# A change to a kernel

A Trainium2 kernel in raw Bass. Each change is traced through the code before it is run; then its result is given, and at the end why.

## The inputs

From the reference program:

~~~python
D_MODEL = 1024
BATCH = 1
SEQ = 256
DEPTH = 1
HEAD_DIM = D_MODEL // 8
DN_HEADS = 4
DN_DK = HEAD_DIM
DN_DV = HEAD_DIM
DN_CONV = 4
DN_CHUNK = 64
FOX_HEADS = 4
FOX_HD = HEAD_DIM
FOX_BLOCK = 128
MOE_EXPERTS = 32
MOE_TOPK = 4
MOE_FF = D_MODEL
MOE_BLOCK = 128
SWIGLU_LIMIT = 7.0
SWIGLU_ALPHA = 1.702
N_MOD = 6
RMS_EPS = 1e-6
L2_EPS = 1e-6
DN_QKV = DN_HEADS * (2 * DN_DK + DN_DV)
DN_W = DN_HEADS * DN_DV
FOX_W = FOX_HEADS * FOX_HD
IN_SIZES = (DN_QKV, DN_W, DN_HEADS, DN_HEADS, 3 * FOX_W, FOX_HEADS, D_MODEL, D_MODEL)
N_IN = sum(IN_SIZES)
kernel_name = "hybrid_deltanet_fox_moe_adaln"
_drawn_inputs = setup_inputs
def setup_inputs(seed: int = 0) -> dict:
    key = jax.random.key(seed)
    ks = jax.random.split(key, 24)
    f32 = jnp.float32
    nrm = jax.random.normal
    x = nrm(ks[0], (BATCH, SEQ, D_MODEL), f32)
    c = nrm(ks[1], (BATCH, D_MODEL), f32)
    w_ada = nrm(ks[2], (DEPTH, D_MODEL, N_MOD * D_MODEL), f32) * (0.5 * D_MODEL ** -0.5)
    b_ada = 0.02 * nrm(ks[3], (DEPTH, N_MOD * D_MODEL), f32)
    g_norm1 = 1.0 + 0.02 * nrm(ks[4], (DEPTH, D_MODEL), f32)
    w_in = nrm(ks[5], (DEPTH, D_MODEL, N_IN), f32) * D_MODEL ** -0.5
    conv_w = nrm(ks[6], (DEPTH, DN_CONV, DN_QKV), f32) * DN_CONV ** -0.5
    a_log = jnp.log(jax.random.uniform(ks[7], (DEPTH, DN_HEADS), f32, 1.0, 16.0))
    dt = jnp.exp(jax.random.uniform(ks[8], (DEPTH, DN_HEADS), f32, math.log(1e-3), math.log(1e-1)))
    dt_bias = jnp.log(jnp.expm1(dt))
    g_onorm = 1.0 + 0.02 * nrm(ks[9], (DEPTH, DN_DV), f32)
    b_fgate = jax.random.uniform(ks[10], (DEPTH, FOX_HEADS), f32, 1.0, 4.0)
    w_o_delta = nrm(ks[11], (DEPTH, DN_W, D_MODEL), f32) * DN_W ** -0.5
    w_o_fox = nrm(ks[12], (DEPTH, FOX_W, D_MODEL), f32) * FOX_W ** -0.5
    w_out = nrm(ks[13], (DEPTH, D_MODEL, D_MODEL), f32) * D_MODEL ** -0.5
    g_norm2 = 1.0 + 0.02 * nrm(ks[14], (DEPTH, D_MODEL), f32)
    w_router = nrm(ks[15], (DEPTH, D_MODEL, MOE_EXPERTS), f32) * D_MODEL ** -0.5
    b_router = 0.01 * nrm(ks[16], (DEPTH, MOE_EXPERTS), f32)
    w_gate_up = nrm(ks[17], (DEPTH, MOE_EXPERTS, D_MODEL, 2 * MOE_FF), f32) * D_MODEL ** -0.5
    b_gate_up = 0.01 * nrm(ks[18], (DEPTH, MOE_EXPERTS, 2 * MOE_FF), f32)
    w_down = nrm(ks[19], (DEPTH, MOE_EXPERTS, MOE_FF, D_MODEL), f32) * MOE_FF ** -0.5
    b_down = 0.01 * nrm(ks[20], (DEPTH, MOE_EXPERTS, D_MODEL), f32)
    g_final = 1.0 + 0.02 * nrm(ks[21], (D_MODEL,), f32)
    return {"x": x, "c": c, "w_ada": w_ada, "b_ada": b_ada, "g_norm1": g_norm1, "w_in": w_in,
            "conv_w": conv_w, "a_log": a_log, "dt_bias": dt_bias, "g_onorm": g_onorm, "b_fgate": b_fgate,
            "w_o_delta": w_o_delta, "w_o_fox": w_o_fox, "w_out": w_out, "g_norm2": g_norm2,
            "w_router": w_router, "b_router": b_router, "w_gate_up": w_gate_up, "b_gate_up": b_gate_up,
            "w_down": w_down, "b_down": b_down, "g_final": g_final}
def setup_inputs(seed=0):
    import zlib
    import numpy as np
    out = dict(_drawn_inputs(seed))
    spreads = {}
    factors = {'g_norm1': 2.874,
     'g_onorm': 4.882,
     'b_gate_up': 55.644,
     'b_down': 64.0,
     'g_final': 7.412,
     'g_norm2': 6.842,
     'b_router': 7.585}
    for name, (base, spread) in spreads.items():
        noise = np.random.default_rng([zlib.crc32(name.encode()), seed]).standard_normal(out[name].shape)
        drawn = base * np.exp(spread * noise) if base else spread * noise
        out[name] = __import__('jax').numpy.asarray(drawn.astype(out[name].dtype))
    for name, factor in factors.items():
        out[name] = (out[name] * factor).astype(out[name].dtype)
    return out
~~~

## The kernel

This version passes the check below. Parts that the changes do not touch are left out, as marked.

~~~python
from contextlib import ExitStack
import concourse.bass as bass
from concourse import mybir
F32 = mybir.dt.float32
U32 = mybir.dt.uint32
F32R = mybir.dt.float32r
ALU = mybir.AluOpType
ACT = mybir.ActivationFunctionType
AX = mybir.AxisListType
P = 128
BIG = 1e30
def mask_columns():
# ... lines 13 to 18 left out
    for pack in (kept, early):
        at, d = 0, {}
# ... lines 21 to 25 left out
def layer_kernel(nc, x, c, w_ada, b_ada, g_norm1, w_in, conv_w, a_log, dt_bias, g_onorm, b_fgate,
# ... lines 27 to 29 left out
    KD = D // P
# ... lines 31 to 35 left out
    E = w_router.shape[2]
# ... lines 37 to 44 left out
    UNIT = 2048
    NSTREAM = 8
# ... lines 47 to 55 left out
    with ExitStack() as ctx:
# ... lines 57 to 65 left out
        ps = ctx.enter_context(nc.psum_tensor("ps", [P, 8, 512], F32))
# ... lines 67 to 69 left out
        def S(name):
            if name not in sems:
                sems[name] = ctx.enter_context(nc.semaphore(name))
            return sems[name]
# ... lines 74 to 78 left out
        def arena_r(name, at, n):
            return rounded(name, ring_at + 4 * (NSTREAM * UNIT + at), n)
# ... lines 81 to 94 left out
        mod = keep(o + 128, 48)
        vecs = keep(o + 176, 121)
        small = keep(o + 297, 704)
        wrout = keep(o + 1001, 256).rearrange("p (k c) -> p k c", k=KD)
        gt2_row = keep(o + 1257, 1024)
        wrout_runs = keep(o + 2281, 256).rearrange("p (k c) -> p k c", k=KD)
# ... lines 101 to 105 left out
        xT = keep(6144, 2048).rearrange("p (k n) -> p k n", k=KD)
# ... lines 107 to 112 left out
        gt2b = keep(2048, 1024).rearrange("p (k n) -> p k n", k=KD)
# ... lines 114 to 153 left out
        def km(name):
            a, w = KEPT[name]
            return masks_kept[:, a:a + w]
# ... lines 157 to 159 left out
        ident = km("ident")
# ... lines 161 to 174 left out
        A1, A2 = sm(8), sm(8)
        fmax, fsum = sm(8).rearrange("p (t h) -> p t h", t=TT), sm(8).rearrange("p (t h) -> p t h", t=TT)
        oss = sm(8).rearrange("p (t h) -> p t h", t=TT)
        brout = sm(32)
# ... lines 179 to 187 left out
        A2_runs, B2_runs = sm(8), sm(8)
        lpart, lconst = sm(32), sm(32)
# ... lines 190 to 193 left out
        wsmall_lo_r = arena_r("wsmall_lo", 21520 + KD * 12, KD * 12).rearrange("p (k c) -> p k c", k=KD)
        wsmall_hi_r = arena_r("wsmall_hi", 21520, KD * 12).rearrange("p (k c) -> p k c", k=KD)
# ... lines 196 to 212 left out
        def bank(b, a=0, n=512):
            return ps[:, b, a:a + n]
        win3 = w_in[0].rearrange("(k p) n -> p k n", p=P)
        def ada_unit(part, k):
            return w_ada[0, k * P:(k + 1) * P, part * UNIT:(part + 1) * UNIT], None
        def win_unit(col):
            return win3[:, :, col:col + 256], ("p (k n) -> p k n", dict(k=KD))
        def columns_unit(w, col, n):
            kk = UNIT // n
# ... lines 222 to 226 left out
        UNITS = ada_part(0) + win_part("dn", 0, range(6))
# ... lines 228 to 232 left out
        UNITS += [("wo_fox", u, columns_unit(w_o_fox, 512 * u, 512)) for u in range(2)]
        UNITS += [("wo_delta", u, columns_unit(w_o_delta, 512 * u, 512)) for u in range(2)]
        UNITS += [("w_out", u, columns_unit(w_out, 256 * u, 256)) for u in range(4)]
        NUNITS = len(UNITS)
        UNIT_AT = {(name, i): n for n, (name, i, _) in enumerate(UNITS)}
# ... lines 238 to 245 left out
        WHOLE = 1
        SPLIT = [("dn", u) for u in range(WHOLE, 6)] + [("fqk", u) for u in range(4)]
        SPLIT += [("fv", u) for u in range(2)] + [("z", u) for u in range(2)]
        BEFORE_GATES = len(SPLIT)
        SPLIT += [("gates", u) for u in range(8)]
        AFTER_GATES = len(SPLIT)
# ... lines 252 to 260 stand in the diff
            return hi_bufs[HI_BUF[n]].rearrange("p (k n) -> p k n", k=split_rows(n))
        def split_half(n, m):
            w = UNIT // split_rows(n) // 2
            return slice(m * w, (m + 1) * w)
        def unit_sb(n):
            return ring[:, n % NSTREAM, :]
        lo_slots = [rounded(f"w_lo{k}", ring_at + 4 * UNIT * k, UNIT) for k in range(NSTREAM)]
        def unit_r(n):
            return lo_slots[n % NSTREAM]
        def unit_arrived(pe, name, i):
            n = UNIT_AT[(name, i)]
            pe.wait_ge(S(f"slot_in{n % NSTREAM}"), 16 * (n // NSTREAM + 1))
            return unit_sb(n)
        STREAMED = [16 * len(range(k, NUNITS, NSTREAM)) for k in range(NSTREAM)] + [0] * 12
# ... lines 275 to 278 left out
        def _(sp):
            def stream(n):
                _, _, (src, view) = UNITS[n]
                if n >= NSTREAM:
                    name, i, _ = UNITS[n - NSTREAM]
                    if name not in SUMMED_NAMES:
                        sp.wait_ge(S("unit_used"), USED_AT[(name, i)])
                    elif i < KD - 1:
                        sp.wait_ge(S("ada_added"), sums_before(int(name[3]), i) + 2)
                    else:
                        sp.wait_ge(S("ada_summed"), SUMMED.index(int(name[3])) + 1)
                dst = unit_sb(n)
                if view:
                    dst = dst.rearrange(view[0], **view[1])
                sp.dma_start(dst, src).then_inc(S(f"slot_in{n % NSTREAM}"), 16)
            sp.dma_start(xtok, x[0].rearrange("(t p) d -> p t d", p=P)).then_inc(S("x_in"), 16)
            for n in range(KD):
                stream(n)
            sp.dma_start(wsmall[:, :, 0:8], win3[:, :, COL_SMALL:COL_SMALL + 8]).then_inc(S("wsmall_in"), 16)
            sp.dma_start(wsmall[:, :, 8:12], win3[:, :, COL_F:COL_F + 4]).then_inc(S("wsmall_in"), 16)
            for n in range(KD, KD + 6):
                stream(n)
            sp.dma_start(masks_early, early_masks).then_inc(S("early_in"), 16)
            for dst, src in ((alog_b, a_log[0]), (dt_b, dt_bias[0]), (fg_b, b_fgate[0]), (brout, b_router[0])):
                sp.dma_start(dst, src.partition_broadcast(P)).then_inc(S("narrow_in"), 16)
            sp.dma_start(wrout, w_router[0].rearrange("(k p) e -> p k e", p=P)).then_inc(S("narrow_in"), 16)
            for i, src in enumerate((b_ada[0, 3 * D:4 * D], b_ada[0, 4 * D:5 * D], g_norm2[0])):
                sp.dma_start(run_rows[2 * i:2 * i + 2, :], src.rearrange("(r n) -> r n", r=2)).then_inc(
                    S("run_in"), 16)
            sp.dma_start(wrout_runs.rearrange("p (r k) c -> p r (k c)", k=4),
# ... lines 309 to 311 left out
            def load_gu(e, par, v, k0=0, kk=4, refill=False):
                s0 = par * KD + 4 * v + k0
                sp.dma_start(flat[:, s0 * UNIT:(s0 + kk) * UNIT].rearrange("p (k n) -> p k n", k=kk),
# ... lines 315 to 317 left out
                return w_down[0, e, j * 4 * P:(j + 1) * 4 * P, :].rearrange("(p k) n -> p (k n)", k=4)
            def load_dn(e, par, j):
                if j == 1:
                    sp.dma_start(flat[:, 18 * UNIT:20 * UNIT], dn_rows(e, 1)).then_inc(S("dn_high_in"), 16)
                elif par == 0:
# ... lines 323 to 336 stand in the diff
            load_gu(1, 1, 0, 2, 2)
            sp.wait_ge(S("yb_ps"), 4)
            load_gu(0, 0, 1, 2, 2)
            sp.wait_ge(S("ya_ps"), 4)
            load_gu(0, 0, 0, 0, 2)
            load_gu(1, 1, 1, 0, 2)
            sp.wait_ge(S("merged_ready"), 4)
# ... lines 344 to 349 stand in the diff
            sp.wait_ge(S("gt2_ps"), 1)
            sp.wait_ge(S("rstd_ready"), 2)
            load_dn(1, 1, 0)
            def next_gu(I, i, par, vs=range(2)):
                for v in vs:
# ... lines 355 to 361 left out
            def next_dn(I, i, par, j):
# ... lines 363 to 366 left out
                load_dn(i * 2 + par, par, j)
# ... lines 368 to 387 left out
            def last_by_need(I, i):
# ... lines 389 to 396 left out
                for half, sem in enumerate((S("dn_last_in0"), S("dn_last_in1"))):
                    at = 4 * UNIT + half * UNIT
                    sp.dma_start(flat[:, at:at + UNIT].rearrange("p (k n) -> p k n", k=2),
                                 rows[:, 2 * half:2 * half + 2, :]).then_inc(sem, 16)
# ... lines 401 to 422 left out
            for t, d, step in ((0, 0, 3), (0, 1, 5), (1, 1, 6)):
                cols = slice(512 * d, 512 * d + 512)
                sp.wait_ge(S("norm_steps"), step)
                sp.dma_start(out[0, t * P:(t + 1) * P, cols], x2[:, t, cols]).then_inc(S("out_done"), 16)
        @block.tensor
        def _(pe):
            def mm(dst, lhsT, rhs, start, stop):
                return pe.matmul(dst, lhsT, rhs, start=start, stop=stop, skip_group_check=True)
            pe.wait_ge(S("small_in"), 112)
            pe.transpose(bank(7, 0, 121), vrows[0:121, :], ident[0:121, 0:121]).then_inc(S("vecs_t"), 1)
# ... lines 433 to 507 left out
            def project_split(name, u, ms):
# ... lines 509 to 511 left out
                lo = unit_r(UNIT_AT[(name, u)]).rearrange("p (k n) -> p k n", k=KD)
# ... lines 513 to 517 left out
                for m in ms:
                    cols = slice(m * P, (m + 1) * P)
                    pe.wait_ge(S("split_lo"), 2 * ns + (2 if name == "fv" else m + 1))
# ... lines 521 to 572 left out
            mm(bank(2, 328, 8), km("ones"), g8[:, 0, :], False, True).then_inc(S("cums_ps"), 1)
# ... lines 574 to 582 left out
            for half in range(2):
                pe.wait_ge(S("qk_sq_ready"), half + 1)
# ... lines 585 to 604 left out
            for t in range(TT):
                for h in range(H):
                    last = pe.transpose(bank(3 + t, h * P, P), vT[:, h, t * P:(t + 1) * P], ident)
# ... lines 608 to 618 left out
            for t in range(TT):
                for h in range(H):
                    last = pe.transpose(bank((2, 7)[t], h * P, P), Xm[:, t, h, :], ident)
# ... lines 622 to 625 left out
            for s in range(1, LEVELS):
# ... lines 627 to 640 left out
                if s == 1:
                    for h in range(H):
                        last = mm(bank((2, 7)[h // 2], (h % 2) * T, T), fqk[:, h, P:T], fqk[:, H + h, :], True, True)
                    last.then_inc(S("fox_ps"), 1)
                if s == 2:
                    for h in range(H):
                        last = mm(bank(2, h * P, P), fqk[:, h, 0:P], fqk[:, H + h, 0:P], True, True)
                    last.then_inc(S("fox_ps"), 1)
                if s == 4:
                    pe.wait_ge(S("fox_p_ready"), 1)
                    for h in range(H):
                        pe.transpose(bank((2, 7)[h // 2], (h % 2) * T, P), fox_p0[:, h, :], ident)
                        last = pe.transpose(bank((2, 7)[h // 2], (h % 2) * T + P, P), fox_p1[:, h, 0:P], ident)
                    last.then_inc(S("fox_ps"), 1)
                if s == 5:
                    for h in range(H):
                        last = pe.transpose(bank(2, h * P, P), fox_p1[:, h, P:T], ident)
                    last.then_inc(S("fox_ps"), 1)
# ... lines 659 to 673 left out
            last.then_inc(S("fox_ps"), 1)
# ... lines 675 to 677 left out
            def split_products(dst, name, u, ms, nk, mov_hi, mov_lo, hi_wait, lo_wait, early=()):
                n = SPLIT_AT[(name, u)]
                hi = hi_buf_r(n)
                lo = unit_r(UNIT_AT[(name, u)]).rearrange("p (k n) -> p k n", k=split_rows(n))
                cols = [slice((m * P) % (UNIT // nk), (m * P) % (UNIT // nk) + P) for m in ms]
# ... lines 683 to 689 stand in the diff
                                last = mm(dst(j), stat[:, k, c], mov_hi[:, k, :], not begun, False)
                                begun = True
                lo_wait()
                for j, c in enumerate(cols):
                    for k in range(nk):
                        last = mm(dst(j), hi[:, k, c], mov_lo[:, k, :], False, k == nk - 1)
                return last
            def branch_columns(name, b, ms, hi_wait=lambda k: None, lo_wait=lambda: None):
                o_hi, o_lo = {"wo_fox": (obT_hi_r, obT_lo_r), "wo_delta": (oaT_hi_r, oaT_lo_r)}[name]
                return split_products(lambda j: bank(b, (ms[j] % 2) * T, T), name, ms[0] // 4, ms, H, o_hi, o_lo,
                                      hi_wait, lo_wait)
            def fox_branch(g):
                if g < 2:
                    pe.wait_ge(S("proj_taken"), nproj[0] - 7 + g)
                branch_columns("wo_fox", g % 2, (2 * g, 2 * g + 1)).then_inc(S("yb_ps"), 1)
# ... lines 705 to 708 left out
            for n in range(NCH):
# ... lines 710 to 728 left out
                elif n % 2:
                    cols = rows if n == 1 else slice(0, P)
                    for h in range(H):
                        last = mm(ps[cols, 3 + t, h * P:(h + 1) * P], attn_t[:, t, h, cols], vnew[:, t, h, :],
                                  False, True)
                    last.then_inc(S("o_ps"), 1)
                if n == 2:
                    pe.wait_ge(S("obT_ready"), 1)
                between_vnew[n]()
# ... lines 738 to 751 stand in the diff
                def hi_wait(k):
                    pe.wait_ge(S("oaT_hi_ready"), k // 2 + 1)
# ... lines 754 to 768 stand in the diff
                for j in range(4):
                    last = mm(ps[32 * j:32 * j + 32, 5, 0:T], wrout[:, 4 * half + j, :], xT[:, 4 * half + j, :],
                              half == 0, half == 1)
                if half == 1:
                    last.then_inc(S("logits_ps"), 1)
            pe.wait_ge(S("mod_cols_taken"), 3)
            for g in range(4):
                def hi_wait(k):
                    pe.wait_ge(S("merged_hi_ready"), k // 2 + 1)
                def lo_wait():
                    pe.wait_ge(S("merged_ready"), 4)
                split_products(lambda j: bank((5, 6, 7, 4)[g], j * T, T), "w_out", g, (2 * g, 2 * g + 1), KD,
                               merged_hi_r, merged_lo_r, hi_wait, lo_wait, range(6) if g == 0 else ()).then_inc(
# ... lines 782 to 788 stand in the diff
            pe.wait_ge(S("logits_t_ready"), 1)
            for t in range(TT):
                last = mm(bank(5, 256 + E * t, E), small_t[:, t * P:(t + 1) * P], km("fold"), True, True)
            last.then_inc(S("logits_ps"), 1)
            pe.wait_ge(S("gt2b_ready"), 1)
            for k in range(KD):
                last = mm(bank(6 + k // 4, (k % 4) * P, P), gt2b[:, k, :], ident, True, True)
            last.then_inc(S("gt2_ps"), 1)
            pe.wait_ge(S("chosen_ready"), 1)
            mm(bank(4, 0, TT * E), km("before"), chosen.rearrange("p t e -> p (t e)"), True, False)
            mm(bank(4, E, E), km("ones"), chosen[:, 0, :], False, True).then_inc(S("route_ps"), 1)
            mm(bank(5, 320, E), km("ones"), chosen[:, 0, :], True, False)
            mm(bank(5, 320, E), km("ones"), chosen[:, 1, :], False, True).then_inc(S("route_ps"), 1)
            def open_transposes():
                pe.wait_ge(S("gate_w_ready"), 1)
                for t in range(TT):
                    last = pe.transpose(ps[0:E, 7, t * P:(t + 1) * P], gate_w[:, t, :], ident)
# ... lines 806 to 812 left out
            def gather(n):
                pe.wait_ge(S("onehot_ready"), n)
                for half in range(2):
                    b = 7 - half
                    for kk in range(4):
                        k = 4 * half + kk
# ... lines 819 to 828 left out
            def gate_up(i, par, first=False, opening=False, halves_before=None):
                extra = {0: 32, 4: 16} if par == 0 and not opening else {}
                for k in range(KD):
# ... lines 832 to 838 left out
                    elif k % 2 == 0 and halves_before is not None:
# ... lines 840 to 844 left out
            def act_transposes(i, par):
                pe.wait_ge(S("act_ready"), i * 2 + (par + 1))
                fours = gate_a.rearrange("s (p k) -> s k p", k=4)
                for kk in range(4):
                    last = pe.transpose(bank(7, kk * P, P), fours[:, kk, :], ident)
                last.then_inc(S("act_t_ps"), 1)
            def down(i, par, high, js=range(2), acts=None, last_of=None, to=6):
                e = i * 2 + par
                acts = act_t if acts is None else acts
                if js[0] == 0:
                    pe.wait_ge(S("act_t_ready"), e + 1)
                for k in range(4 * js[0], 4 * js[-1] + 4):
# ... lines 857 to 859 left out
                    if kk == 0 and j == 1 and last_of is None:
                        pe.wait_ge(S("dn_high_in"), high + (par * 16 + 16))
                    lhsT = acts[:, kk * P + j * 64:kk * P + j * 64 + 64]
                    if j == 0:
                        unit = dn_kept if par else flat[:, 16 * UNIT:18 * UNIT]
                    elif last_of is None:
# ... lines 866 to 870 left out
                    for d in range(2):
                        at = kk * 1024 + d * 512
# ... lines 873 to 950 left out
        def _(act):
            chain = [0]
            def link(ins):
                chain[0] += 1
                ins.then_inc(S("act_chain"), 1)
                act.wait_ge(S("act_chain"), chain[0])
# ... lines 957 to 964 left out
            xTf = xT.rearrange("p k n -> p (k n)")
# ... lines 966 to 970 left out
            act.wait_ge(S("xss_ps"), 1)
            link(A(rstd, bank(5, 0, T), ACT.Ln, scale=1.0 / D, bias=km("rms_eps")))
            A(rstd, rstd, ACT.Exp, scale=-0.5).then_inc(S("rstd_ready"), 1)
            def split_hi(n, m):
                name, u = SPLIT[n]
# ... lines 976 to 987 stand in the diff
                    act.wait_ge(S("attn_ready"), 1)
                elif HI_BUF[n] == 3:
                    act.wait_ge(S("M_ready"), LEVELS - 1)
                elif HI_BUF[n] == 4:
                    act.wait_ge(S("fox_ps"), 5)
                elif prev is not None:
                    if m == 0 and name != "fv" and SPLIT[prev][0] != "fv":
                        act.wait_ge(S("half_used"), prev + 1)
                    else:
                        act.wait_ge(S("unit_used"), USED_AT[SPLIT[prev]])
                A(hi_buf_r(n)[:, :, cols], w[:, :, cols], ACT.Copy).then_inc(S("split_hi"), 1)
            act.wait_ge(S("A1_ready"), 1)
            for k in range(4, KD):
                last = A(hT_first[:, k, :], hT_first[:, k, :], ACT.Identity, scale=A1[:, k:k + 1],
                         bias=mod[:, k:k + 1])
# ... lines 1003 to 1006 left out
            split_hi(0, 0)
            split_hi(0, 1)
            split_hi(1, 0)
            split_hi(1, 1)
            nproj = [0]
            def take(name, u):
# ... lines 1013 to 1015 left out
                if 2 <= ahead < BEFORE_GATES:
                    split_hi(ahead, 0)
                    split_hi(ahead, 1)
# ... lines 1019 to 1049 left out
            for half in range(2):
                A(tmp[:, half * 1024:(half + 1) * 1024],
                  qkv[:, 4 * half:4 * half + 4, :].rearrange("p h n -> p (h n)"), ACT.Square).then_inc(
# ... lines 1053 to 1059 left out
            for i, b in enumerate((2, 7, 5, 6)):
                last = A(tmp[:, i * 512:(i + 1) * 512], bank(b), ACT.Ln, bias=km("rms_eps"))
            last.then_inc(S("qk_ss_taken"), 1)
            act.wait_ge(S("qk_ss_taken"), 1)
            for half in range(2):
                dst = tmp[:, half * 1024:(half + 1) * 1024]
# ... lines 1066 to 1076 left out
            for n in range(BEFORE_GATES, BEFORE_GATES + 2):
                split_hi(n, 0)
                split_hi(n, 1)
            take("gates", 0)
            for s in range(1, LEVELS):
# ... lines 1082 to 1084 left out
                split_hi(BEFORE_GATES + s + 1, 0)
# ... lines 1086 to 1092 left out
                if s == 4:
                    act.wait_ge(S("fox_ps"), 3)
# ... lines 1095 to 1097 left out
                if s == 5:
                    act.wait_ge(S("fox_ps"), 4)
                    A(fox_pt1, bank(2).rearrange("p (h n) -> p h n", h=H), ACT.Copy).then_inc(S("fox_pt_ready"), 1)
                take("gates", s)
                split_hi(BEFORE_GATES + s + 1, 1)
# ... lines 1103 to 1107 left out
            act.wait_ge(S("fox_ps"), 5)
            A(obT_hi_r, ps[:, 5:7, :].rearrange("p b (h n) -> p (b h) n", h=2), ACT.Copy).then_inc(
                S("obT_hi_ready"), 1)
            def split_unit(name, u):
                for m in range(2):
                    split_hi(SPLIT_AT[(name, u)], m)
            split_unit("gates", LEVELS + 1)
            for q in range(4):
# ... lines 1116 to 1150 stand in the diff
                dst = h2tok[:, t, 512 * b:512 * b + 512].rearrange("s (k p) -> s p k", k=4)
                return A(dst, runs_of(bank(2 * t + b)), ACT.Copy)
            for b in range(2):
                act.wait_ge(S("x1_summed"), b + 1)
                if b == 1:
# ... lines 1156 to 1176 left out
            def take_xg(n):
                act.wait_ge(S("xg_ps"), n)
                for k in range(4):
                    last = A(xg[:, k, :], bank(7, k * P, P), ACT.Identity, scale=A2_runs[:, k:k + 1],
                             bias=B2_runs[:, k:k + 1])
# ... lines 1182 to 1204 left out
            A(ssum[:, 0:1], km("rms_eps"), ACT.Sqrt)
# ... lines 1206 to 1226 left out
        def _(dve):
            chain = [0]
            def link(ins):
                chain[0] += 1
                ins.then_inc(S("dve_chain"), 1)
                dve.wait_ge(S("dve_chain"), chain[0])
            TTn, TS, STT, CP = dve.tensor_tensor, dve.tensor_scalar, dve.scalar_tensor_tensor, dve.tensor_copy
# ... lines 1234 to 1236 left out
            CP(cb, vecs[:, 0:KD].unsqueeze(2).to_broadcast([P, KD, 32])).then_inc(S("cb_ready"), 1)
            dve.wait_ge(S("x_t"), 2)
            CP(xTf[:, 0:1024].rearrange("p (b n) -> p b n", b=2), ps[:, 0:2, :]).then_inc(S("xT_half"), 1)
# ... lines 1240 to 1243 left out
            def take_mod(part, b):
# ... lines 1245 to 1249 left out
                if part > 0:
# ... lines 1251 to 1254 left out
                    add = run_vecs[:, 2 * part - 2:2 * part, :].rearrange("p s (u k) -> p s u k", u=2)
# ... lines 1256 to 1258 left out
            def take_mod_rows(part, b):
# ... lines 1260 to 1263 left out
                CP(mod_rows, bank(b)).then_inc(S("mod_rows_sb"), 1)
# ... lines 1265 to 1273 left out
            TTn(hT_lo_r, hT_first, hT_hi_r.bitcast(F32), ALU.subtract).then_inc(S("hT_split"), 1)
            dve.wait_ge(S("wsmall_in"), 32)
            link(CP(wsmall_hi_r, wsmall))
            TTn(wsmall_lo_r, wsmall, wsmall_hi_r.bitcast(F32), ALU.subtract).then_inc(S("hT_split"), 1)
            def add_rows(part, k):
                n = UNIT_AT[(f"ada{part}", k)]
                w = unit_sb(n)
                dve.wait_ge(S(f"slot_in{n % NSTREAM}"), 16 * (n // NSTREAM + 1))
# ... lines 1282 to 1327 left out
            CP(gb, g8.unsqueeze(3).to_broadcast([P, TT, 2 * H, P])).then_inc(S("decay_steps"), 1)
# ... lines 1329 to 1343 left out
            for half in range(2):
                dve.wait_ge(S("qk_rstd"), half + 1)
# ... lines 1346 to 1349 left out
                else:
                    TTn(v, v, r, ALU.mult).then_inc(S("unit_qk"), 1)
# ... lines 1352 to 1398 left out
            TTn(qn, qn, exg, ALU.mult).then_inc(S("qd_ready"), 1)
# ... lines 1400 to 1402 left out
            CP(Um[:, 1], bank(7).rearrange("p (h n) -> p h n", h=H)).then_inc(S("U_ready"), 1)
            for s in range(1, LEVELS):
# ... lines 1405 to 1408 left out
                TTn(Um, Um, ps[:, 5:7, :].rearrange("p t (h n) -> p t h n", h=H), ALU.subtract).then_inc(
                    S("U_ready"), 1)
                if s < LEVELS - 1:
                    dve.wait_ge(S("RX_ps"), s)
                    TTn(Xm, Xm, ps[:, 3:5, :].rearrange("p t (h n) -> p t h n", h=H), ALU.subtract).then_inc(
# ... lines 1414 to 1416 left out
                if s == 1:
                    dve.wait_ge(S("fox_ps"), 1)
                    for j, b in enumerate((2, 7)):
                        last = STT(fox_p1[:, 2 * j:2 * j + 2, :], bank(b).rearrange("p (h n) -> p h n", h=2), SCALE,
                                   fox_e1[:, 2 * j:2 * j + 2, :], ALU.mult, ALU.subtract)
                    last.then_inc(S("fox_s_taken"), 1)
                if s == 2:
                    dve.wait_ge(S("fox_ps"), 2)
                    STT(fox_p0, bank(2).rearrange("p (h n) -> p h n", h=H), SCALE, fox_e0, ALU.mult,
                        ALU.subtract).then_inc(S("fox_s_taken"), 1)
                    dve.wait_ge(S("fox_s_taken"), 2)
                    dve.tensor_reduce(fmax[:, 0, :], fox_p0, AX.X, ALU.max)
                    link(dve.tensor_reduce(fmax[:, 1, :], fox_p1, AX.X, ALU.max))
# ... lines 1430 to 1433 left out
                if s == 3:
                    dve.wait_ge(S("fox_exp"), 1)
                    link(dve.reciprocal(fsum, fsum))
                    TTn(fox_p0, fox_p0, fsum[:, 0, :].unsqueeze(2).to_broadcast([P, H, P]), ALU.mult)
                    TTn(fox_p1, fox_p1, fsum[:, 1, :].unsqueeze(2).to_broadcast([P, H, T]), ALU.mult).then_inc(
                        S("fox_p_ready"), 1)
            def take_yb(g):
                dve.wait_ge(S("yb_ps"), g + 1)
                gb_ms = gates[:, 8 + 2 * g:10 + 2 * g, :]
                TTn(gb_ms, bank(g % 2).rearrange("p (m n) -> p m n", m=2), gb_ms, ALU.mult).then_inc(S("yb_taken"), 1)
# ... lines 1444 to 1446 left out
            CP(vnew[0:CH, 0], ps[0:CH, 2, :].rearrange("p (h n) -> p h n", h=H)).then_inc(S("vnew_ready"), 1)
            dve.wait_ge(S("uw_taken"), 1)
            for n in range(NCH):
                t, r = n // 2, (n % 2) * CH
                rows = slice(r, r + CH)
                if n > 0:
                    dve.wait_ge(S("ws_ps"), n)
                    TTn(vnew[rows, t], u_sb[rows, t], ps[rows, 2, :].rearrange("p (h n) -> p h n", h=H),
                        ALU.subtract).then_inc(S("vnew_ready"), 1)
                if n < 2:
                    add_rows(2, 4 + 2 * n)
                if n < NCH - 1:
                    dve.wait_ge(S("ds_ps"), n + 1)
                    if n == 0:
                        last = CP(state, bank(7).rearrange("p (h n) -> p h n", h=H))
                    else:
                        for h in range(H):
                            last = STT(state[:, h, :], state[:, h, :], eg[:, h, n:n + 1], bank(7, h * P, P),
                                       ALU.mult, ALU.add)
                    last.then_inc(S("state_ready"), 1)
                    if n == 0:
                        dve.wait_ge(S("obT_hi_ready"), 1)
                        TTn(obT_lo_r, ps[:, 5:7, :].rearrange("p b (h n) -> p (b h) n", h=2),
                            obT_hi_r.bitcast(F32), ALU.subtract).then_inc(S("obT_ready"), 1)
                    if n < 2:
                        add_rows(2, 5 + 2 * n)
                    else:
                        take_yb(0)
                    dve.wait_ge(S("state_ready"), n + 1)
            take_mod_rows(2, 6)
            take_yb(1)
            dve.wait_ge(S("oss_ready"), 1)
            link(dve.reciprocal(oss, oss))
# ... lines 1480 to 1489 stand in the diff
                    zT[:, 2 * j:2 * j + 2, :], ALU.mult, ALU.mult).then_inc(S("oaT_raw"), 1)
            for j in range(2):
                hs = slice(2 * j, 2 * j + 2)
                dve.wait_ge(S("oaT_hi_ready"), j + 1)
# ... lines 1494 to 1504 stand in the diff
                dve.wait_ge(S("ya_ps"), g + 1)
                TTn(gates[:, ms, :], bank(3 + g % 2).rearrange("p (m n) -> p m n", m=2), gates[:, ms, :],
                    ALU.mult).then_inc(S("ya_taken"), 1)
                dve.wait_ge(S("yb_taken"), g + 1)
                dve.wait_ge(S("ya_taken"), g + 1)
                TTn(gates[:, ms, :], gates[:, ms, :], gates[:, 8 + 2 * g:10 + 2 * g, :], ALU.add).then_inc(
                    S("merged_raw"), 1)
# ... lines 1512 to 1524 stand in the diff
            dve.wait_ge(S("logits_ps"), 1)
            CP(small_t, bank(5, 0, T)).then_inc(S("logits_t_ready"), 1)
# ... lines 1527 to 1532 stand in the diff
            for t in range(TT):
                link(dve.max(top8[:, t, :], lg[:, t, :]))
                link(dve.max_index(idx_u[:, t, :], top8[:, t, :], lg[:, t, :]))
            link(CP(idx8, idx_u))
            each = [P, TT, TOPK, E]
            link(TTn(picks, km("iota_expert").unsqueeze(1).unsqueeze(1).to_broadcast(each),
                     idx8[:, :, 0:TOPK].unsqueeze(3).to_broadcast(each), ALU.is_equal))
            dve.tensor_reduce(chosen, picks.rearrange("p t j e -> p t e j"), AX.X, ALU.add).then_inc(
# ... lines 1541 to 1545 left out
            link(STT(posm, bank(4, 0, 64).rearrange("p (t e) -> p t e", t=TT), 1.0, chosen, ALU.add, ALU.mult))
            def weigh_choices():
                dve.wait_ge(S("top_exp"), 1)
                link(dve.reciprocal(ssum[:, 2:4], ssum[:, 2:4]))
                link(TTn(top8[:, :, 0:TOPK], top8[:, :, 0:TOPK], ssum[:, 2:4].unsqueeze(2).to_broadcast([P, TT, TOPK]),
                         ALU.mult))
                link(TTn(picks, picks, top8[:, :, 0:TOPK].unsqueeze(3).to_broadcast([P, TT, TOPK, E]), ALU.mult))
                dve.tensor_reduce(gate_w, picks.rearrange("p t j e -> p t e j"), AX.X, ALU.add).then_inc(
# ... lines 1554 to 1556 left out
                link(dve.tensor_reduce(rounds_part, counts, AX.X, ALU.max))
                link(TS(rounds_f, rounds_part, SLOTS + 0.5, None, ALU.is_ge))
                for n in range(2, T // SLOTS):
                    link(STT(rounds_f, rounds_part, n * SLOTS + 0.5, rounds_f, ALU.is_ge, ALU.add))
                CP(rounds_u, rounds_f).then_inc(S("rounds_ready"), 1)
                dve.wait_ge(S("route_ps"), 3)
                CP(scat[0:E, :], ps[0:E, 7, 0:T])
                dve.wait_ge(S("gt2_taken"), 1)
                dve.wait_ge(S("bdown_in"), 16)
                TTn(ypair, ypair, gt2_row, ALU.mult).then_inc(S("bdown_ready"), 1)
            def build(dst, i, weigh):
                for par in range(2):
                    for t in range(TT):
                        col = i * 2 + par
                        d = dst[:, t, par * SLOTS:(par + 1) * SLOTS]
                        if weigh:
                            last = TS(d, km("iota_slot"), posm[:, t, bass.ds(col, 1)], gate_w[:, t, bass.ds(col, 1)],
                                      ALU.is_equal, ALU.mult)
                        else:
                            last = TS(d, km("iota_slot"), posm[:, t, bass.ds(col, 1)], x1_rstd[:, t:t + 1],
                                      ALU.is_equal, ALU.mult)
                return last
            def select(e, par):
                rows = km("bias_row").rearrange("p (h e) -> p h e", h=2)[:, :, bass.ds(e, 1)]
                return CP(sel_r[:, par, :].rearrange("p (h c) -> p h c", h=2), rows.to_broadcast([P, 2, SLOTS]))
            def take_xg(n):
                dve.wait_ge(S("xg_ps"), n)
                for k in range(4, KD):
                    last = TS(xg[:, k, :], bank(6, (k - 4) * P, P), A2_runs[:, k:k + 1], B2_runs[:, k:k + 1],
                              ALU.mult, ALU.add)
                last.then_inc(S("xg_high_ready"), 1)
            def activate(I, i, par, more):
# ... lines 1589 to 1594 left out
                STT(up_a, up_a, 1.0, gate_a, ALU.add, ALU.mult).then_inc(S("up_done"), 1)
                dve.wait_ge(S("up_done"), e + 1)
                dve.wait_ge(S("sig_ready"), e + 1)
                TTn(gate_a, up_a, sig_a, ALU.mult).then_inc(S("act_ready"), 1)
# ... lines 1599 to 1605 left out
            def move_y(I, par, b=6):
# ... lines 1607 to 1610 left out
                for d in range(2):
                    TTn(ypair[par * 64:par * 64 + 64, d * 512:(d + 1) * 512], ps[64 * d:64 * d + 64, b, :],
                        gt2_row[64 * d:64 * d + 64, d * 512:(d + 1) * 512], ALU.mult).then_inc(S("y_moved"), 1)
            def take_scat(I):
                dve.wait_ge(S("scat_ps"), I + 1)
                CP(scat, bank(7, 0, T)).then_inc(S("scat_ready"), 1)
# ... lines 1617 to 1629 left out
            def one_round(q):
# ... lines 1631 to 1633 left out
                if first:
                    dve.wait_ge(S("route_ps"), 2)
                    CP(counts, bank(5, 320, E)).then_inc(S("slots_taken"), 1)
# ... lines 1637 to 1646 left out
            def later_round(q):
                dve.wait_ge(S("scattered"), q * PAIRS)
                TS(posm, posm, -float(SLOTS), None, ALU.add).then_inc(S("posm_moved"), 1)
# ... lines 1650 to 1655 left out
            TS(x1_eps, x1_ss[:, :, 0], 1.0 / D, EPS, ALU.mult, ALU.add).then_inc(S("x1_eps_ready"), 1)
            TTn(x2[:, 1, 0:512], bank(2), flat[:, 0:512], ALU.mult).then_inc(S("norm_steps"), 1)
            def normed(t, d):
                cols = slice(512 * d, 512 * d + 512)
                STT(x2[:, t, cols], bank(2 * t + d), oss[:, 1, t:t + 1], flat[:, cols], ALU.mult,
# ... lines 1661 to 1668 left out
        def _(pool):
            def split_lo(n):
                name, u = SPLIT[n]
                lo = unit_sb(UNIT_AT[(name, u)]).rearrange("p (k n) -> p k n", k=split_rows(n))
                lo_r = unit_r(UNIT_AT[(name, u)]).rearrange("p (k n) -> p k n", k=split_rows(n))
                for m in range(2):
                    cols = split_half(n, m)
# ... lines 1676 to 1682 stand in the diff
            pool.wait_ge(S("bias_split"), 1)
            for half in range(2):
                hi, lo = slice(64 * half, 64 * half + E), slice(64 * half + E, 64 * half + 2 * E)
                pool.tensor_copy(bias_r[hi], bias_raw[hi]).then_inc(S("bias_split"), 1)
# ... lines 1687 to 1693 stand in the diff
            pool.wait_ge(S("zeroed"), 1)
            pool.dma_start(ypair[0:E, :], b_down[0]).then_inc(S("bdown_in"), 16)
_INS = ["x", "c", "w_ada", "b_ada", "g_norm1", "w_in", "conv_w", "a_log", "dt_bias", "g_onorm", "b_fgate",
        "w_o_delta", "w_o_fox", "w_out", "g_norm2", "w_router", "b_router", "w_gate_up", "b_gate_up",
        "w_down", "b_down", "g_final"]
def constant_masks():
# ... lines 1700 to 1703 left out
    m = {"ident": r == q, "iota_slot": np.broadcast_to(np.arange(1, 65), (P, 64)),
         "iota_expert": np.broadcast_to(np.arange(32), (P, 32)), "rms_eps": np.full((P, 1), 1e-6),
         "cum_chunk": same & (r <= q), "suffix_chunk": same & (r > q), "cum_all_ones": np.concatenate([r <= q, np.ones((P, P))], 1), "ones": np.ones((P, P)),
         "before": r < q,
# ... lines 1708 to 1715 left out
    for d, n in mask_columns():
        a = np.zeros((P, n), np.float32)
        for name, (at, w) in d.items():
            a[:, at:at + w] = m[name]
# ... lines 1720 to 1739 left out
~~~

## The check

Each version is built for the chip and then run in the instruction-level simulator with its race detector on. The run must end, and the outputs must be finite and agree with the reference within bounds. A version can fail by a data race, a semaphore race, a deadlock, NaN or inf, wrong values, a read of memory that it has not written, or a refusal by the build. The simulator fills memory that was never written with NaN and refuses most reads of bytes that still belong to an earlier tile. The race detector takes semaphore waits and drains, with what follows from them, as order. Queue order serves between TensorE's matmuls and transposes, except in the row-tile case below; on another engine it does not order a compute instruction's write after an earlier compute instruction's read, whatever the distance. It also counts as data races, when nothing orders them, two engines on one PSUM bank and 32-partition quadrant, reads included; two matmuls from different row tiles of one tiling mode into one bank and quadrant; and two Pool instructions in which different Q7 cores both read or both write the same 16 partitions, the cores being counted from each operand's start partition. A wait on an engine's compute instruction covers its earlier compute instructions. Most reads of SBUF or PSUM bytes last written under another tensor's name are refused, padding included.

## Change 1, to the kernel above

~~~diff
--- before.py
+++ after.py
@@ -252,9 +252,9 @@
         SPLIT += [("wo_fox", u) for u in range(2)] + [("wo_delta", u) for u in range(2)]
         SPLIT += [("w_out", u) for u in range(4)]
         SPLIT_AT = {unit: n for n, unit in enumerate(SPLIT)}
-        HI_BUF = [n % 2 for n in range(BEFORE_GATES)] + [0, 1, 1, 1, 2, 2, 3, 4] + [3, 4] * 4
+        HI_BUF = [n % 2 for n in range(BEFORE_GATES)] + [0, 1, 1, 1, 2, 2, 3, 4] + [5, 6, 3, 4] * 2
         HI_PREV = [max([j for j in range(n) if HI_BUF[j] == b], default=None) for n, b in enumerate(HI_BUF)]
-        hi_bufs = [arena_r(f"w_hi{b}", at, UNIT) for b, at in enumerate((0, UNIT, 22528, 14336, 12288))]
+        hi_bufs = [arena_r(f"w_hi{b}", at, UNIT) for b, at in enumerate((0, UNIT, 22528, 14336, 12288, 16384, 18432))]
         def split_rows(n):
             return 4 if SPLIT[n][0] in ("wo_fox", "wo_delta") else KD
         def hi_buf_r(n):
@@ -323,14 +323,9 @@
                     sp.dma_start(flat[:, 16 * UNIT:18 * UNIT], dn_rows(e, 0)).then_inc(S("dn_even_in"), 16)
                 else:
                     sp.dma_start(dn_kept, dn_rows(e, 0)).then_inc(S("dn_odd_in"), 16)
-            first_branch = UNIT_AT[("wo_fox", 0)]
-            for n in range(KD + 6, first_branch + 1):
+            for n in range(KD + 6, NUNITS):
                 stream(n)
-            sp.wait_ge(S("fox_ps"), 5)
-            load_dn(0, 0, 0)
-            for n in range(first_branch + 1, NUNITS):
-                stream(n)
-            assert first_branch % NSTREAM == 6 and NUNITS % NSTREAM == 6
+            assert UNIT_AT[("wo_fox", 0)] % NSTREAM == 6 and NUNITS % NSTREAM == 6
             sp.wait_ge(S("oT_ps"), 1)
             load_dn(0, 0, 1)
             sp.wait_ge(S("oaT_ready"), 2)
@@ -344,6 +339,7 @@
             load_gu(1, 1, 0, 0, 2)
             sp.wait_ge(S("out_ps"), 2)
             load_gu(0, 0, 0, 2, 2)
+            load_dn(0, 0, 0)
             sp.wait_ge(S("out_ps"), 4)
             load_gu(0, 0, 1, 0, 2)
             load_gu(1, 1, 1, 2, 2)
@@ -683,7 +679,11 @@
                 begun = False
                 for ks in (early, [k for k in range(nk) if k not in early]):
                     for j, c in enumerate(cols):
-                        pe.wait_ge(S("split_lo"), 2 * n + 1 + c.start // (UNIT // nk // 2))
+                        half = c.start // (UNIT // nk // 2)
+                        if name == "w_out":
+                            pe.wait_ge(S("out_lo"), 2 * u + 1 + half)
+                        else:
+                            pe.wait_ge(S("split_lo"), 2 * n + 1 + half)
                         for k in ks:
                             hi_wait(k)
                             for stat in (hi, lo):
@@ -738,14 +738,13 @@
             pe.wait_ge(S("yb_taken"), 1)
             fox_branch(2)
             mod_transposes(2, 6)
-            pe.wait_ge(S("yb_taken"), 2)
-            branch_columns("wo_fox", 1, (6,))
             pe.wait_ge(S("on_ready"), 1)
             for h in range(H):
                 for t in range(TT):
                     last = pe.transpose(bank((2, 7)[h // 2], (h % 2) * T + t * P, P), o_sb[:, t, h, :], ident)
             last.then_inc(S("oT_ps"), 1)
-            branch_columns("wo_fox", 1, (7,)).then_inc(S("yb_ps"), 1)
+            pe.wait_ge(S("yb_taken"), 2)
+            branch_columns("wo_fox", 1, (6, 7)).then_inc(S("yb_ps"), 1)
             for g in range(4):
                 if g >= 2:
                     pe.wait_ge(S("ya_taken"), g - 1)
@@ -754,15 +753,12 @@
                 def lo_wait():
                     pe.wait_ge(S("oaT_ready"), 2)
                 branch_columns("wo_delta", 3 + g % 2, (2 * g, 2 * g + 1), hi_wait, lo_wait).then_inc(S("ya_ps"), 1)
-                if g == 1:
-                    pe.wait_ge(S("lpart_ready"), 1)
-                    mm(bank(2, 0, E), km("ones"), lpart, True, True).then_inc(S("lconst_ps"), 1)
             def token_sums(g):
                 for m in (2 * g, 2 * g + 1):
                     pe.wait_ge(S("x1_ready"), m + 1)
                     for t in range(TT):
-                        last = mm(bank(2 * t + m // 4, (m % 4) * P, P), xT[:, m, t * P:(t + 1) * P], ident,
-                                  m % 4 == 0, False)
+                        last = pe.matmul(bank(2 * t + m // 4, (m % 4) * P, P), xT[:, m, t * P:(t + 1) * P], ident,
+                                         start=m % 4 == 0, stop=False, is_transpose=True, skip_group_check=True)
                 if g % 2 == 1:
                     last.then_inc(S("x1_summed"), 1)
             def raw_logits(half):
@@ -782,7 +778,11 @@
                     S("out_ps"), 1)
                 if g > 0:
                     token_sums(g - 1)
+                if g == 1:
+                    pe.wait_ge(S("lpart_ready"), 1)
+                    mm(bank(5, 384, E), km("ones"), lpart, True, True).then_inc(S("lconst_ps"), 1)
                 if g == 2:
+                    pe.wait_ge(S("lconst_taken"), 1)
                     raw_logits(0)
             token_sums(3)
             raw_logits(1)
@@ -976,12 +976,12 @@
                 w = unit_arrived(act, name, u).rearrange("p (k n) -> p k n", k=split_rows(n))
                 cols = split_half(n, m)
                 prev = HI_PREV[n]
-                if n >= AFTER_GATES:
+                if HI_BUF[n] in (5, 6) and prev is None:
+                    act.wait_ge(S("fox_ps"), 5)
+                elif n >= AFTER_GATES:
                     before, v = SPLIT[prev]
                     if before == "gates":
                         act.wait_ge(S("unit_used"), USED_AT[SPLIT[prev]])
-                    elif before == "w_out":
-                        act.wait_ge(S("out_ps"), v + 1)
                     else:
                         act.wait_ge(S({"wo_fox": "yb_ps", "wo_delta": "ya_ps"}[before]), 2 * v + 2)
                 elif HI_BUF[n] == 2 and prev is None:
@@ -1116,35 +1116,35 @@
                 act.dma_start(bias_raw[E * q:E * q + E, :, :],
                               b_gate_up[0].rearrange("e (b h n) -> e h b n", b=2, h=2)[:, q // 2]).then_inc(
                     S("bias_in"), 16)
+            split_unit("wo_fox", 0)
             take("gates", LEVELS)
-            split_unit("wo_fox", 0)
+            split_unit("wo_fox", 1)
             take("gates", LEVELS + 1)
-            split_unit("wo_fox", 1)
             split_unit("wo_delta", 0)
             for t in range(TT):
                 act.wait_ge(S("o_ps"), t + 1)
                 for h in range(H):
                     last = A(u_sb[:, t, h, :], bank(3 + t, h * P, P), ACT.Square,
                              accum_out=oss[:, t, h:h + 1])
+                if t == 0:
+                    split_unit("wo_delta", 1)
             link(last)
             A(oss, oss, ACT.Sqrt, scale=1.0 / HD, bias=km("rms_eps")).then_inc(S("oss_ready"), 1)
             A(ssum[:, 0:1], km("rms_eps"), ACT.Sqrt)
-            split_hi(SPLIT_AT[("wo_delta", 1)], 0)
+            split_unit("w_out", 0)
             for j in range(2):
                 act.wait_ge(S("oaT_raw"), j + 1)
                 A(oaT_hi_r[:, 2 * j:2 * j + 2, :], zT[:, 2 * j:2 * j + 2, :], ACT.Copy).then_inc(S("oaT_hi_ready"), 1)
-            split_hi(SPLIT_AT[("wo_delta", 1)], 1)
+            split_unit("w_out", 1)
             def take_merged(g):
                 ms = slice(2 * g, 2 * g + 2)
                 act.wait_ge(S("merged_raw"), g + 1)
                 A(merged_hi_r[:, ms, :], gates[:, ms, :], ACT.Copy).then_inc(S("merged_hi_ready"), 1)
-            take_merged(0)
-            take_merged(1)
-            split_unit("w_out", 0)
-            take_merged(2)
-            take_merged(3)
-            for u in range(1, 4):
-                split_unit("w_out", u)
+            for g in range(4):
+                take_merged(g)
+                if g == 1:
+                    split_unit("w_out", 2)
+            split_unit("w_out", 3)
             def runs_of(a):
                 return a.rearrange("s (p k) -> s p k", k=4)
             def take_h2tok(t, b):
@@ -1480,10 +1480,10 @@
             for t in range(TT):
                 last = per_head(o_sb[:, t], 3 + t, oss[:, t, :])
             last.then_inc(S("on_ready"), 1)
+            take_yb(2)
             take_mod(2, 6)
             STT(A2_runs, A2_runs, 1.0, run_vecs[:, 4:6, :].rearrange("p r k -> p (r k)"), ALU.add, ALU.mult)
             link(STT(A2, mod[:, 32:40], 1.0, vec("g2", 0, KD), ALU.add, ALU.mult))
-            take_yb(2)
             dve.wait_ge(S("oT_ps"), 1)
             for j, b in enumerate((2, 7)):
                 STT(zT[:, 2 * j:2 * j + 2, :], bank(b).rearrange("p (h n) -> p h n", h=2), vec("go"),
@@ -1494,11 +1494,16 @@
                 TTn(oaT_lo_r[:, hs, :], zT[:, hs, :], oaT_hi_r[:, hs, :].bitcast(F32), ALU.subtract).then_inc(
                     S("oaT_ready"), 1)
             take_yb(3)
-            TTn(wrout, wrout, A2.unsqueeze(2).to_broadcast([P, KD, E]), ALU.mult)
-            link(TTn(wrout_runs, wrout_runs, B2_runs.unsqueeze(2).to_broadcast([P, KD, E]), ALU.mult))
-            dve.tensor_reduce(lpart, wrout_runs.rearrange("p k e -> p e k"), AX.X, ALU.add).then_inc(
-                S("lpart_ready"), 1)
-            CP(gt2b, mod[:, 40:48].unsqueeze(2).to_broadcast([P, KD, P])).then_inc(S("gt2b_ready"), 1)
+            def out_lo(u):
+                n = SPLIT_AT[("w_out", u)]
+                lo = unit_sb(UNIT_AT[("w_out", u)]).rearrange("p (k n) -> p k n", k=KD)
+                lo_r = unit_r(UNIT_AT[("w_out", u)]).rearrange("p (k n) -> p k n", k=KD)
+                for m in range(2):
+                    cols = split_half(n, m)
+                    dve.wait_ge(S("split_hi"), 2 * n + m + 1)
+                    TTn(lo_r[:, :, cols], lo[:, :, cols], hi_buf_r(n)[:, :, cols].bitcast(F32),
+                        ALU.subtract).then_inc(S("out_lo"), 1)
+            out_lo(0)
             dve.wait_ge(S("bias_split"), 5)
             for g in range(4):
                 ms = slice(2 * g, 2 * g + 2)
@@ -1512,13 +1517,23 @@
                 dve.wait_ge(S("merged_hi_ready"), g + 1)
                 TTn(merged_lo_r[:, ms, :], gates[:, ms, :], merged_hi_r[:, ms, :].bitcast(F32),
                     ALU.subtract).then_inc(S("merged_ready"), 1)
-            dve.wait_ge(S("lconst_ps"), 1)
-            TTn(lconst, bank(2, 0, E), brout, ALU.add)
+            out_lo(1)
+            out_lo(2)
             for g in range(4):
                 dve.wait_ge(S("out_ps"), g + 1)
                 for m in (2 * g, 2 * g + 1):
                     STT(xT[:, m, :], bank((5, 6, 7, 4)[g], (m % 2) * T, T), mod[:, 16 + m:17 + m],
                         xT[:, m, :], ALU.mult, ALU.add).then_inc(S("x1_ready"), 1)
+                if g == 0:
+                    out_lo(3)
+                    TTn(wrout, wrout, A2.unsqueeze(2).to_broadcast([P, KD, E]), ALU.mult)
+                    link(TTn(wrout_runs, wrout_runs, B2_runs.unsqueeze(2).to_broadcast([P, KD, E]), ALU.mult))
+                    dve.tensor_reduce(lpart, wrout_runs.rearrange("p k e -> p e k"), AX.X, ALU.add).then_inc(
+                        S("lpart_ready"), 1)
+                    CP(gt2b, mod[:, 40:48].unsqueeze(2).to_broadcast([P, KD, P])).then_inc(S("gt2b_ready"), 1)
+                if g == 1:
+                    dve.wait_ge(S("lconst_ps"), 1)
+                    TTn(lconst, bank(5, 384, E), brout, ALU.add).then_inc(S("lconst_taken"), 1)
                 if g == 2:
                     dve.wait_ge(S("ss_half"), 1)
                     TS(x1_eps, x1_ss[:, :, 0], 1.0 / D, EPS, ALU.mult, ALU.add).then_inc(S("x1_eps_ready"), 1)
@@ -1527,6 +1542,7 @@
             dve.wait_ge(S("rstd_ready"), 2)
             link(dve.reciprocal(x1_rstd, x1_rstd))
             dve.wait_ge(S("logits_ps"), 2)
+            dve.wait_ge(S("lconst_taken"), 1)
             for t in range(TT):
                 last = STT(lg[:, t, :], bank(5, 256 + E * t, E), x1_rstd[:, t:t + 1], lconst, ALU.mult, ALU.add)
             link(last)
@@ -1676,7 +1692,7 @@
                     pool.wait_ge(S("split_hi"), 2 * n + m + 1)
                     pool.tensor_tensor(lo_r[:, :, cols], lo[:, :, cols], hi_buf_r(n)[:, :, cols].bitcast(F32),
                                        ALU.subtract).then_inc(S("split_lo"), 1)
-            for n in range(SPLIT_AT[("wo_delta", 0)]):
+            for n in range(SPLIT_AT[("wo_fox", 1)]):
                 split_lo(n)
             pool.wait_ge(S("bias_in"), 64)
             pool.tensor_copy(bias_hi_r, bias_raw).then_inc(S("bias_split"), 1)
@@ -1687,7 +1703,7 @@
                 pool.tensor_tensor(bias_r[lo], bias_raw[lo], bias_hi_r[lo].bitcast(F32), ALU.subtract).then_inc(
                     S("bias_split"), 1)
             pool.wait_ge(S("bias_split"), 5)
-            for n in range(SPLIT_AT[("wo_delta", 0)], len(SPLIT)):
+            for n in range(SPLIT_AT[("wo_fox", 1)], SPLIT_AT[("w_out", 0)]):
                 split_lo(n)
             pool.wait_ge(S("logits_ps"), 1)
             pool.memset(ypair, 0.0).then_inc(S("zeroed"), 1)
~~~

### Trace

1. The diff, in order.
 - `HI_BUF` and `hi_bufs`: new rounded buffers 5 and 6 at arena 16384 and 18432. wo_fox 0,1 take 5,6; wo_delta 0,1 take 3,4; w_out 0..3 take 5,6,3,4.
 - SP: `load_dn(0, 0, 0)` moves from behind `fox_ps` 5 to behind `out_ps` 2; streaming runs straight to NUNITS.
 - `split_products`: w_out waits on new semaphore `out_lo`.
 - PE: oT transposes ahead of wo_fox (6,7), now one group in bank 1.
 - PE: lconst matmul goes from bank 2 to bank 5 columns 384..415; `token_sums` uses `is_transpose=True`.
 - ACT: new wait branch in `split_hi`, splits reordered.
 - DVE: take_yb(2) earlier, `out_lo`, router scaling and gt2b later, `lconst_taken`.
 - Pool: bias split before wo_fox 1; no w_out.

2. Are arena 16384..20479 free when ACT first writes buffers 5 and 6? Lo slots start at `ring_at + 4 * UNIT * k`, the arena at `ring_at + 4 * NSTREAM * UNIT`. The tail loads treat `flat` as the same run from the ring: slots 0..7 are ring, so flat 32768 is arena 16384. `flat[:, 16 * UNIT:18 * UNIT]` is 32768..36863, arena 16384..20479, exactly buffers 5 and 6. The old kernel let a DMA overwrite it after `fox_ps` 5; ACT now waits the same `fox_ps` 5 before the first write of each. The declaration of `flat` is left out, but the asserts on `% NSTREAM == 6` agree with this mapping.

3. When does load_dn(0,0,0) overwrite them? Last occupants are w_out 0 and 1. `out_ps` 2 is attached to the last matmul of g=1, and PE had waited `out_lo` 1..4, so the DVE reads of both hi buffers are finished too. Closed by `sp.wait_ge(S("out_ps"), 2)`.

4. Reuse of hi buffers, by hand. w_out 0 (5): prev wo_fox 0, `yb_ps` 2*0+2 = 2; groups g=0,1 use m=0..3, which is unit 0. w_out 1 (6): `yb_ps` 4. w_out 2 (3): prev wo_delta 0, `ya_ps` 2. w_out 3 (4): `ya_ps` 4. wo_delta 0,1: prev gates 6,7, `unit_used`. Pool's reads of a hi buffer precede PE's `split_lo` waits: m=0,1 give half 0 and m=2,3 half 1, so both halves are covered by the second group.

5. Counters. `split_hi` is absolute, so ACT must split in SPLIT order: gates 7, wo_fox 0, wo_fox 1, wo_delta 0, wo_delta 1, w_out 0,1,2,3. It does. Pool's `split_lo` goes in order and stops before w_out 0. `out_lo(u)` raises 2u+1 and 2u+2; PE waits `2 * u + 1 + half`, with UNIT//8 = 256 and starts 0 and 128, giving halves 0 and 1. One engine increments each. The DMA's arrival reaches DVE through ACT's `unit_arrived` and `split_hi`.

6. Does the order hang? ACT waits for wo_fox 0 and 1 before takes 6 and 7. Those arrivals need earlier ring users; the middle of UNITS is left out, but PE's gates projections use hi splits already done and takes two back, so takes 6 and 7 are not needed for them. wo_delta 1 between the two Squares needs gates 7 used and its slot; DVE's last `add_rows` is in scan trip 1 and does not need ACT's second Square.
 Then: w_out 0 needs `yb_ps` 2, raised during the scan. w_out 1 needs `yb_ps` 4; PE gets there after on_ready, oT and `yb_taken` 2, and take_yb(1) stands before on_ready. DVE's take_yb(2) needs `yb_ps` 3, from `fox_branch(2)`, before mod_transposes. It closes.

7. Tail cycle test. DVE out_lo(0) needs w_out 0 split, done before ACT's oaT copies. Merged 0,1 need `ya_ps` 1,2; ACT then splits w_out 2 on `ya_ps` 2, then merged 2,3, then w_out 3. PE g=0 needs `out_lo` 2 and `merged_ready` 4; DVE issues out_lo(1), out_lo(2) before waiting `out_ps` 1, and out_lo(3) after it. PE g=1 and g=2 need counts up to 6, g=3 needs 8. No cycle.

8. Bank 5 for lconst. g=0 of w_out fills bank 5 columns 0..511. The new matmul has start=True and writes 384..415. It follows `token_sums(0)`, which waits `x1_ready` 2, so DVE has read m=0,1 from bank 5. `lpart_ready` comes from DVE after x1 of g=0, needing only `out_ps` 1. DVE reads 384..415 after `lconst_ps`; `raw_logits(0)` writes bank 5 only after `lconst_taken`. Its clearing of bits loses nothing, the value being taken. Closed by `pe.wait_ge(S("lconst_taken"), 1)`.

9. Router scaling. `raw_logits(0)` reads wrout; PE's `lpart_ready` wait covers the earlier DVE product. `lconst` has an own-engine wait before `lg`. gt2b at keep 2048..3071 is written later than before but before `gt2b_ready`; the passing kernel kept gt2b alive there throughout this interval, so no other data can be due in it.

10. token_sums as transposes. Banks 0..3 later receive the expert sums, since `stop=False` is kept and `normed` reads `bank(2 * t + d)`. Does a transpose without start lose the bits? The Trainium skill's PSUM page says the 1- and 2-byte transpose never accumulates and clears bits, but an fp32 transpose set its bits. xT, ident and ps are all F32. m=0 clears the bank and writes columns 0..127; m=1,2,3 find clear bits, overwrite and set. Later matmuls then add onto x1. Operands are [128,128] data as stationary and identity moving, so the value is the same transpose. The rule for a separate start flag in the builder is not printed.

11. Bank 1, group (6,7): one start at the first matmul, the second column range overwrites on clear bits. `yb_taken` 2 precedes it. oT goes to banks 2 and 7 after on_ready as before. Bank 2 no longer holds lconst; its next writer is token_sums(0), t=1, after DVE's oaT reads.

12. Pool's bias split now starts without waiting for wo_fox 1's hi split, which had implied gates 7 used. Could `bias_hi_r` or `bias_r` lie on bytes that gates projections still read? Their declarations are left out. bias_raw itself was already filled by DMA before that point, and DVE still waits `bias_split` 5 before the merged buffers. No printed line shows an overlap; this remains open. PE's wait for wo_fox 1 lo cannot deadlock, as the bias split needs only `bias_in` 64, issued before ACT's wo_fox 0 split.

13. Weighing. No fault is met in the printed lines. The riskiest new access is ACT's write of buffers 5 and 6 over the down-weight area, closed at its start by `act.wait_ge(S("fox_ps"), 5)` and at its end by SP's `out_ps` 2. Remaining doubt lies in the placement of the bias buffers (a race) and in the flagged transposes. The forecast is that the version passes.

Verdict before the run: it passes the check (chance of passing: 77 in 100).

### Result

The version passed the check. It also gave the right result on a Trainium2 chip.

## Why change 1 passed

A near version failed with a data race:

~~~text
PsumBankConflict: PSUM bank conflict (core 0): DVE READ(ps) and the earlier PE WRITE(ps) both use PSUM bank 5, partitions 0-31, and nothing orders them: the earlier instruction is PE instruction #1880 and engine DVE is only synchronized with PE instructions through #1879.
Prior Instruction I-3023 :  PE Matmult out=[dt.float32@ps_set+2560:[[4096, 32], [1, 256]]] in=[dt.float32@kept_set+6144:[[13866, 128], [1, 256]], dt.float32@kept_set+11050:[[13866, 128], [1, 32]]] start_tensor_calc=True stop_tensor_calc=False tile_size=(128, 32) tile_position=(0, 0) 
[cut]
~~~

From that version to this one:

~~~diff
--- before.py
+++ after.py
@@ -779,7 +779,9 @@
                 if g > 0:
                     token_sums(g - 1)
-                if g == 2:
+                if g == 1:
                     pe.wait_ge(S("lpart_ready"), 1)
                     mm(bank(5, 384, E), km("ones"), lpart, True, True).then_inc(S("lconst_ps"), 1)
+                if g == 2:
+                    pe.wait_ge(S("lconst_taken"), 1)
                     raw_logits(0)
             token_sums(3)
@@ -1530,7 +1532,8 @@
                         S("lpart_ready"), 1)
                     CP(gt2b, mod[:, 40:48].unsqueeze(2).to_broadcast([P, KD, P])).then_inc(S("gt2b_ready"), 1)
-                if g == 2:
+                if g == 1:
                     dve.wait_ge(S("lconst_ps"), 1)
                     TTn(lconst, bank(5, 384, E), brout, ALU.add).then_inc(S("lconst_taken"), 1)
+                if g == 2:
                     dve.wait_ge(S("ss_half"), 1)
                     TS(x1_eps, x1_ss[:, :, 0], 1.0 / D, EPS, ALU.mult, ALU.add).then_inc(S("x1_eps_ready"), 1)
~~~

The easiest place to break is PSUM bank 5. `mm(bank(5, 384, E), km("ones"), lpart, True, True)` puts the router constant there. DVE reads it with `TTn(lconst, bank(5, 384, E), brout, ALU.add)`, and PE then writes raw logits into the same bank. `pe.wait_ge(S("lconst_taken"), 1)` before `raw_logits(0)` makes PE wait for the DVE read.

The near version had no such wait. It issued the constant's matmul and `raw_logits(0)` back to back at g = 2. Its message fits: DVE was ordered only through PE #1879, likely the constant's matmul, which carries `lconst_ps`. The clashing #1880 starts at `ps_set+2560`, which is 5*512, spans 32 partitions by 256 columns and starts a group: `raw_logits(0)` with j = 0. The exact DVE read is not named; it is likely the `lconst` add, the read behind `lconst_ps`.

Columns 0..255 and 384..415 are disjoint, which does not help. The check's text, the message and the Trainium skill's PSUM page all forbid two engines on one bank and quadrant unordered.

Moving the constant to g = 1 lets DVE take it before PE's g = 2 logits. It is placed after `token_sums(0)`, whose `x1_ready` 2 orders DVE's reads of the g = 0 output in bank 5 before the matmul. The wait closes no cycle, since DVE's g = 1 work needs only `out_ps` 2 and `lconst_ps`.

The trace in hindsight. The forecast was right. Step 8 decided it, quoting the `lconst_taken` wait and also covering the matmul's entry into bank 5. Step 13 ranked the buffer 5 and 6 writes as riskiest; the near run shows a failure in bank 5 instead.

Step 12 is false in "the bias split needs only `bias_in` 64": Pool first runs `split_lo` through wo_fox 0, which also waits for `split_hi`. The conclusion stands, since ACT's wo_fox 0 split does not wait for wo_fox 1. Step 8 is false in "needing only `out_ps` 1": `out_lo(3)` stands before `lpart_ready` on DVE and waits for ACT's `split_hi` of w_out 3. No cycle follows, since that split waits for `ya_ps` 4 and the merged copies ahead of it, and none of these needs `lpart_ready`.

Step 2's layout of `flat`, step 6's claim on gates "two back", and step 12's bias buffers rested on left-out lines. The pass settles those doubts for the simulated run, as it does step 10's flagged transposes; the chip run gave the right result too.

To carry over. When a small result moves into a PSUM bank that the matmul engine soon writes again, look for a wait on the reader's completion before that next write, even if the columns are disjoint.
